# A change to a kernel

A Trainium2 kernel in raw Bass. Each change is traced through the code before it is run; then its result is given, and at the end why.

## The inputs

From the reference program:

~~~python
D_MODEL = 1024
BATCH = 1
SEQ = 256
DEPTH = 2
GRID_W = 64
CTX_LEN = 256
HEAD_DIM = 64
ROPE_THETA = 10000.0
NORM_EPS = 1e-6
NEG_INF = -1e30
SWA_HEADS = 8
SWA_KV_HEADS = 2
WINDOW = 128
BLOCK = 128
RWKV_HEADS = 8
RWKV_WIDTH = RWKV_HEADS * HEAD_DIM
DECAY_LORA = 64
AAA_LORA = 64
GATE_LORA = 128
RWKV_GN_EPS = 64e-5
DIFF_HEADS = 4
DIFF_V_DIM = 2 * HEAD_DIM
DIFF_SUBLN_EPS = 1e-5
N_BRANCHES = 3
D_FF = 2816
N_EXPERTS = 8
TOP_K = 2
D_FF_EXPERT = 3584
MOE_BLOCK = 128
N_DENSE = (DEPTH + 1) // 2
N_MOE = DEPTH // 2
SWA_Q = SWA_HEADS * HEAD_DIM
SWA_KV = SWA_KV_HEADS * HEAD_DIM
RWKV_SPLITS = (RWKV_WIDTH, RWKV_WIDTH, RWKV_WIDTH, DECAY_LORA, DECAY_LORA, AAA_LORA, AAA_LORA, GATE_LORA)
RWKV_COLS = 3 * RWKV_WIDTH + 2 * DECAY_LORA + 2 * AAA_LORA + GATE_LORA
DIFF_QK = DIFF_HEADS * 2 * HEAD_DIM
DIFF_V = DIFF_HEADS * DIFF_V_DIM
IN_SPLITS = (SWA_Q, SWA_KV, SWA_KV, RWKV_COLS, DIFF_QK, DIFF_QK, DIFF_V, N_BRANCHES * D_MODEL)
~~~

The reference program's inputs, by name, type and shape:

~~~text
x: float32 [1, 256, 1024]
c: float32 [1, 1024]
ctx: float32 [1, 256, 1024]
c_ctx: float32 [1024]
ada_w: float32 [2, 1024, 6144]
ada_b: float32 [2, 6144]
pre_mix_g: float32 [2, 1024]
post_mix_g: float32 [2, 1024]
pre_ffn_g: float32 [2, 1024]
post_ffn_g: float32 [2, 1024]
w_in: float32 [2, 1024, 7296]
swa_sink: float32 [2, 8]
rwkv_mu_prev: float32 [2, 1920]
rwkv_mu_next: float32 [2, 1920]
rwkv_w0: float32 [2, 2, 512]
rwkv_w_up: float32 [2, 2, 64, 512]
rwkv_a0: float32 [2, 2, 512]
rwkv_a_up: float32 [2, 2, 64, 512]
rwkv_g_up: float32 [2, 128, 512]
rwkv_k_k: float32 [2, 512]
rwkv_k_a: float32 [2, 512]
rwkv_r_k: float32 [2, 8, 64]
rwkv_lnx_g: float32 [2, 512]
rwkv_lnx_b: float32 [2, 512]
diff_lambda: float32 [2, 4, 64]
diff_subln_g: float32 [2, 128]
proj_swa: float32 [2, 512, 1024]
proj_rwkv: float32 [2, 512, 1024]
proj_diff: float32 [2, 512, 1024]
w_out: float32 [2, 1024, 1024]
ffn_w_gate: float32 [1, 1024, 2816]
ffn_w_up: float32 [1, 1024, 2816]
ffn_w_down: float32 [1, 2816, 1024]
router_w: float32 [1, 1024, 8]
moe_w_gate: float32 [1, 8, 1024, 3584]
moe_w_up: float32 [1, 8, 1024, 3584]
moe_w_down: float32 [1, 8, 3584, 1024]
~~~

## The kernel

This version passes the check below. Parts that the changes do not touch are left out, as marked.

~~~python
import math
from contextlib import ExitStack
import numpy as np
import concourse.bass as bass
from concourse import mybir
D = 1024
T = 512
SEQ = 256
KT = D // 128
HD = 64
CH = 64
NCH = T // CH
# ... lines 13 to 16 left out
NE = 8
SW_COLS, RW_COLS, DF_COLS = 768, 1920, 1536
C_RW = SW_COLS
# ... lines 20 to 24 left out
NEG = -1e30
VEC = {}
_at = 0
for _n, _w in [("pre_mix", 8), ("post_mix", 8), ("pre_ffn", 8), ("post_ffn", 8), ("ada_b", 48), ("mu_p", 15),
               ("mu_n", 15), ("w0", 8), ("a0", 8), ("k_k", 4), ("k_a", 4), ("r_k", 4), ("ln_g", 4), ("ln_b", 4),
               ("subln", 1)]:
    VEC[_n] = (_at, _w)
    _at += _w
VEC_L = _at
def tables():
# ... lines 35 to 38 left out
    cosT, sinT = np.zeros((128, SEQ), f), np.zeros((128, SEQ), f)
    perm, swap = np.zeros((128, 128), f), np.zeros((128, 128), f)
# ... lines 41 to 44 left out
        cosT[p], sinT[p] = np.cos(ang), np.sin(ang)
# ... lines 46 to 50 left out
    eye = np.eye(128, dtype=f)
    blk = np.kron(np.eye(2), np.full((64, 64), 1 / 64)).astype(f)
    r, c = np.arange(128)[:, None], np.arange(128)[None, :]
    band = np.concatenate([np.where(c <= r, 0, NEG), np.where(c >= r, 0, NEG)], 1).astype(f)
    r, c = (np.arange(128) % 64)[:, None], np.arange(64)[None, :]
    later = [lambda a, b: a > b, lambda a, b: a < b]
    two = lambda g: np.stack([g(0), g(1)], 1).astype(f)
    masks = [two(lambda d: later[d](c, r))]
    incl = two(lambda d: later[d](c, r) | (c == r))
    for m in (1, 2, 4, 8, 16, 32):
        masks.append(two(lambda d: ((r // (2 * m) == c // (2 * m)) & (r // m != c // m) & later[d](r, c))
                         | ((r == c) & (m > 1))))
    masks.append(two(lambda d: (r // 2 == c // 2) & later[d](c, r) | (r == c)))
# ... lines 64 to 82 stand in the diff
        self.banks, self.full, self.free = banks, full, free
        self.made = self.taken = self.due = 0
        self.jobs = {}
# ... lines 86 to 89 left out
        self.taken = self.starts[name]
# ... lines 91 to 95 left out
        self.jobs[name] = self.made
    def take(self):
        self.taken += 1
        return self.banks[(self.taken - 1) % len(self.banks)]
class Stream:
    def __init__(self, chunks, sems, slots):
        assert len(sems) == len(slots)
        self.chunks, self.sems, self.slots = chunks, sems, slots
        self.in_count = []
        total = [0] * len(sems)
        for n, parts in enumerate(chunks):
            total[n % len(sems)] += 16 * len(parts)
            self.in_count.append(total[n % len(sems)])
        self.arrived = 0
        self.released = []
    def landed(self):
        return self.sems[self.arrived % len(self.sems)], self.in_count[self.arrived]
    def arrive(self):
        self.arrived += 1
        return self.slots[(self.arrived - 1) % len(self.slots)]
    def release(self, ring):
        self.released.append((ring.full, ring.made))
# ... lines 118 to 120 left out
    def __call__(self, sem, k=1):
        self.n[sem.name] = self.n.get(sem.name, 0) + k
        return self.n[sem.name]
def trunk(nc, io, out):
# ... lines 125 to 128 left out
    AX = mybir.AxisListType
    ctx = ExitStack()
    with ctx:
        def sb(name, shape, dt=f32):
            return ctx.enter_context(nc.sbuf_tensor(name, shape, dt))
        def sem(name):
            return ctx.enter_context(nc.semaphore(name))
        HT = sb("HT", [128, KT, T])
        AT = sb("AT", [128, KT, T])
        SLOTS, SLOT = 3, 4096
        WR = sb("WR", [128, SLOTS, SLOT])
        YA = sb("YA", [128, 4, T])
        YB = sb("YB", [128, 4, T])
        YC = sb("YC", [128, 4, T])
        tab = sb("tab", [128, TAB_W])
        vec = sb("vec", [128, 2 * VEC_L + 16])
        rep = sb("rep", [128, 2, 8 + 256])
        mods = sb("mods", [128, 48, 2])
        coef = sb("coef", [128, 4, KT, 2])
        silc = sb("silc", [128, KT, 32])
        muc = sb("muc", [128, RT_TILES])
        cvec = sb("cvec", [128, 32])
        sink8, cv2 = cvec[:, 8:16], cvec[:, 16:20]
        RS = sb("RS", [128, 2, T])
# ... lines 153 to 155 left out
        sums = nrm[:, 0:12].rearrange("p (b i) -> p b i", i=3)
        h_sum, root1, root2 = (nrm[:, 12 + 4 * i:16 + 4 * i] for i in range(3))
        diag = [RS[:, i, :] for i in range(2)]
        rti = sb("rti", [128, 2, 8], u32)
        flag = sb("flag", [1, 1], mybir.dt.int32)
        AR_W = 21064
        ar = sb("ar", [128, AR_W])
        def V(l, name, i=None):
            a, w = VEC[name]
            a += l * VEC_L
            return vec[:, a:a + w] if i is None else vec[:, a + i:a + i + 1]
# ... lines 167 to 169 left out
        eye, perm, swap, blk, ones = tb("eye"), tb("perm"), tb("swap"), tb("blk"), tb("ones")
        masks = tb("masks").rearrange("p (m d c) -> p m d c", m=8, d=2)
        stacked = tb("stacked").rearrange("p (d c) -> p d c", d=2)
# ... lines 173 to 192 left out
        thw1, adin1 = HTf[:, 1536:2048], HTf[:, 2048:2560]
# ... lines 194 to 199 stand in the diff
        Ks = area(4096, 2)
# ... lines 201 to 204 left out
        late_rows = [PTb[:, i, :] for i in range(2)]
        gap_rows = [ar[:, 12800 + 512 * i:13312 + 512 * i] for i in range(2)]
# ... lines 207 to 213 stand in the diff
        MG = HT
# ... lines 215 to 228 left out
        CAP, NB = 96, 3
# ... lines 230 to 237 left out
        SQm = area(18048, KT, SEQ)
        rt = area(20096, 2, 64)
        FA = YB[:, :, :].rearrange("p j (i t) -> p (j i) t", i=2)
        Atok = YA[:, :, :].rearrange("p (b i) t -> p b (i t)", b=2)
        htmp = area(19456, 2)
        banks = [ctx.enter_context(nc.psum_tensor(f"bank{i}", [128, 512], f32))[:, :] for i in range(8)]
        A = Ring(banks[0:3], sem("a_full"), sem("a_free"))
        V_ = Ring(banks[3:6], sem("v_full"), sem("v_free"))
        S = Ring(banks[6:8], sem("s_full"), sem("s_free"))
# ... lines 247 to 253 left out
        S2 = Ring(banks[6:8], sem("s2_full"), sem("s2_free"))
        flag_ready = sem("flag_ready")
        router_in = sem("router_weights_in")
        swr_ready = sem("logit_weights_ready")
        shift_rows_ready = sem("shift_rows_ready")
# ... lines 259 to 265 stand in the diff
        stored = sem("stored")
        silc_ready = sem("silc_ready")
# ... lines 268 to 273 stand in the diff
        root_ready, diag_ready = sem("token_roots_ready"), sem("diagonals_ready")
        new_sum_ready = sem("new_residual_sum_ready")
        at_scaled = sem("at_scaled")
        at_ready = sem("at_ready")
        dve_step = sem("dve_step")
        to_pe_a = sem("act_to_pe")
        to_pe_v = sem("vector_to_pe")
        to_act = sem("vector_to_act")
# ... lines 282 to 289 left out
        operands_ready, responses_ready = sem("chunk_operands_ready"), sem("chunk_responses_ready")
# ... lines 291 to 295 left out
        def kxn(w, cols):
            return w.rearrange("(k p) n -> p k n", p=128)[:, :, cols]
        def chunk(*parts, to=chunks):
            at, res = 0, []
            for src in parts:
                n = src.shape[1] * src.shape[2]
                res.append((at, src))
                at += n
            assert at <= SLOT
            to.append(res)
# ... lines 306 to 316 stand in the diff
            chunk(small(io["rwkv_w_up"][l].rearrange("d r n -> (d r) n")),
                  small(io["rwkv_a_up"][l].rearrange("d r n -> (d r) n")), small(io["rwkv_g_up"][l]))
# ... lines 319 to 344 left out
            else:
                for e in range(NE):
                    for s_ in range(2):
                        cols = slice(0, 4 * WIDE[0]) if s_ == 0 else slice(4 * WIDE[0], EF)
                        for w in ("moe_w_gate", "moe_w_up"):
                            for k in range(0, KT, 2):
                                chunk(kxn(io[w][0, e], cols)[:, k:k + 2, :], to=expert_chunks)
                    for s_ in range(2):
                        n = WIDE[s_]
# ... lines 354 to 359 stand in the diff
                 AT[:, :, :].rearrange("p k t -> p (k t)")]
        W1 = Stream(expert_chunks, [sem(f"expert_weights_in_{i}") for i in range(len(roomy))], roomy)
        W2 = Stream(expert_chunks * 2, [sem(f"overflow_weights_in_{i}") for i in range(len(roomy))], roomy)
        landed, arrive, release = W.landed, W.arrive, W.release
# ... lines 364 to 386 left out
        def _(pe):
            seen = Seen()
            pe.wait_ge(vectors_in, 16)
# ... lines 390 to 397 stand in the diff
                    g = k % 4
# ... lines 399 to 405 stand in the diff
                pe.wait_ge(ring.free, ring.due)
                for i in range(4):
                    last = mm(bank[:, 2 * i:2 * i + 2], ada_rows(l, j)[:, 128 * i:128 * i + 128], tb("sums")[:, 0:2], True, True)
                last.then_inc(ring.full, 1)
# ... lines 410 to 428 stand in the diff
                bank = V_.claim()
                pe.wait_ge(V_.free, V_.due)
                for n, k in enumerate(order):
                    pe.wait_ge(sq_ready, seen(sq_ready))
                    g = n % 4
                    last = mm(bank[32 * g:32 * g + 32, c0:T], sw[:, 0, k, :], src[:, k, :], n < 4, n >= 4)
                last.then_inc(V_.full, 1)
                V_.done(("sums", name))
# ... lines 437 to 459 left out
            def shift_products():
                pe.wait_ge(swr_ready, seen(swr_ready))
                bank = V_.claim()
                pe.wait_ge(V_.free, V_.due)
                for k in range(KT):
                    g = k % 4
                    last = mm(bank[32 * g:32 * g + 32, 0:2], swr[:, 2, k, :], mods[:, 24 + k, :], k < 4, k >= 4)
                last.then_inc(V_.full, 1)
                V_.done()
# ... lines 469 to 474 left out
            def sums_turned(name, c0):
                pe.wait_ge(V_.free, V_.jobs[("sums", name)])
                bank = S.claim()
                pe.wait_ge(S.free, S.due)
                if name == ("mix", 1):
                    for b in range(2):
                        last = mm(bank[:, 32 * b:32 * b + 19], sum_rows[:, SEQ + 128 * b:SEQ + 128 * b + 128], logit_cols,
                                  True, True)
                for b in range(c0 // 128, 0 if name == ("mix", 1) else 4):
                    last = mm(bank[:, 4 * b:4 * b + 3], sum_rows[:, 128 * b:128 * b + 128],
                              tb("sums")[:, 3 * (b // 2):3 * (b // 2) + 3], True, True)
                last.then_inc(S.full, 1)
                S.done(("sums", name))
# ... lines 488 to 506 left out
            def recurrence_inputs(l):
# ... lines 508 to 519 left out
                pe.wait_ge(*landed())
# ... lines 521 to 526 left out
                for k in range(KT):
                    pe.wait_ge(at_ready, seen(at_ready))
                    for i in range(3):
# ... lines 530 to 536 stand in the diff
                    d, j = n // 4, n % 4
                    if j == 0:
                        pe.wait_ge(*landed())
                        w = arrive().rearrange("p (k n) -> p k n", k=KT)
                    tile(w, j, ("k", "r")[d])
                    if n == 0:
                        ada_turn(l, 4)
                        pe.wait_ge(*landed())
# ... lines 545 to 569 left out
            def recurrence(l):
# ... lines 571 to 588 left out
                def against(i, n0, n1):
                    b = i % 2
                    for n in range(n0, n1, 2):
                        two = []
                        for h in range(2):
                            two.append(V_.claim())
                            pe.wait_ge(V_.free, V_.due)
                            V_.done(("against", l, i, n + h))
                        for q in (n, n + 1):
                            for h in range(2):
                                rows = slice(64 * h, 64 * h + 64)
                                last = mm(two[h][:, 192 * (q - n):192 * (q - n) + 192].rearrange("p (n w) -> p n w", n=3),
                                          BK[b][rows, q, :], MV[rows, b, :, 64 * q:64 * q + 64], True, True)
                                if q == n + 1:
                                    last.then_inc(V_.full, 1)
# ... lines 604 to 655 left out
                def inverse_doubled(i, n):
                    X, XT = Xs[i % 2], XTs[i % 2]
# ... lines 658 to 691 left out
                for i in range(NCH):
                    for n in range(0 if i else 3, 5):
# ... lines 694 to 698 left out
                        if n == 1 and i:
# ... lines 700 to 703 left out
                            if i <= 4:
                                bank = V_.claim()
                                pe.wait_ge(V_.free, V_.due)
                                pe.wait_ge(bonus_ready, seen(bonus_ready))
# ... lines 708 to 716 stand in the diff
                                gram(i + 1)
                            against(i, 6, 8)
# ... lines 719 to 922 left out
            def merge(l):
                c0 = C0s[l]
                for j in range(KT):
# ... lines 926 to 931 left out
                    if j < 4:
# ... lines 933 to 935 left out
                        mm(bank[:, c0:T], ones, SQd[:, j, c0:T], True, True).then_inc(A.full, 1)
# ... lines 937 to 940 left out
                pe.wait_ge(*landed())
# ... lines 942 to 944 left out
                release(V_)
                pe.wait_ge(V_.free, V_.jobs[("merge", l, 2, KT - 1)])
# ... lines 947 to 956 stand in the diff
                    feature_major(w, 4, c0, A, ("wo", l, j), src=MG, beside=lambda i: summed(4 * j + i))
                    release(A)
# ... lines 959 to 966 left out
            def ffn(l):
                pe.wait_ge(*landed())
# ... lines 969 to 1020 left out
            def ranked():
                pe.wait_ge(to_pe_v, seen(to_pe_v))
                sel = [rt[:, b, 48:56] for b in range(2)]
                bank = V_.claim()
                pe.wait_ge(V_.free, V_.due)
                mm(bank[:, 0:8], tb("tri"), sel[0], True, True)
                mm(bank[:, 8:16], ones, sel[0], True, False)
                mm(bank[:, 8:16], tb("tri"), sel[1], False, True)
                mm(bank[:, 16:24], ones, sel[0], True, False)
                last = mm(bank[:, 16:24], ones, sel[1], False, True)
# ... lines 1031 to 1036 stand in the diff
                        two = [A.claim()]
# ... lines 1038 to 1043 left out
                    for b in range(2):
                        last = pe.transpose(two[b][:, 128 * (k % 4):128 * (k % 4) + 128],
# ... lines 1046 to 1055 stand in the diff
                experts(0, A, V_, S, W1, used[0])
                pe.wait_ge(flag_ready, 1)
                crowded = pe.value_load(flag[0:1, 0:1], min_val=0, max_val=1)
                with pe.If(crowded > 0):
# ... lines 1060 to 1062 left out
                    for p in (1, 2):
                        experts(p, A2, V2, S2, W2, used[1])
# ... lines 1065 to 1073 stand in the diff
                def gather(e):
# ... lines 1075 to 1105 left out
                def combine(e, piece):
                    ring = (A, V_)[e % 2]
                    pe.wait_ge(ring.free, ring.jobs[("y", p, e, 1)])
                    two = []
# ... lines 1110 to 1210 left out
                (ffn if l == 0 else moe)(l)
# ... lines 1212 to 1221 stand in the diff
            def a(ins, s, wait=False):
                own[s.name] = own.get(s.name, 0) + 1
                ins.then_inc(s, 1)
                if wait:
                    act.wait_ge(s, own[s.name])
            def f(out, in_, func, **k):
                return act.activation(out, in_, func, **k)
# ... lines 1229 to 1233 left out
            def ada_row(l, j):
                bank = A.take()
                act.wait_ge(A.full, A.taken)
                if j not in (0, 1, 4, 5, 6, 10, 11):
                    act.wait_ge(S.full, S.jobs[("turn", l, j - 2)])
                free(f(ada_rows(l, j), bank[:, :], ACT.Copy))
            def token_root(out, in_):
                a(f(out, in_, ACT.Sqrt, scale=1.0 / D, bias=cvec[:, 0:1]), root_ready)
            def both_roots(name, c0):
                b = slice(c0 // 128, 4)
                act.wait_ge(S.free, S.jobs[("sums", name)])
                token_root(root1[:, b], sums[:, b, 0])
                if name[0] == "mix":
# ... lines 1247 to 1271 stand in the diff
                act.wait_ge(V_.free, V_.jobs[("low", l, 0)])
# ... lines 1273 to 1312 left out
            def recurrence(l):
# ... lines 1314 to 1325 left out
                for i in range(NCH):
                    X, XT = Xs[i % 2], XTs[i % 2]
# ... lines 1328 to 1439 left out
            def ffn(l):
# ... lines 1441 to 1448 left out
                copies(l, 0, AT, "ffn")
            def moe(l):
# ... lines 1451 to 1457 stand in the diff
                        for b in range(2):
                            bank = A.take()
                            act.wait_ge(A.full, A.taken)
                            free(f(Atok[:, b, 128 * k - 384:128 * k + 128], bank[:, :], ACT.Copy))
# ... lines 1462 to 1475 stand in the diff
                    return ring.banks[(ring.jobs[name] - 1) % len(ring.banks)]
                for e in range(NE):
# ... lines 1478 to 1484 left out
                    if e:
                        act.wait_ge(S.full, S.jobs[("combine", p, e - 1, 1, 1)])
# ... lines 1487 to 1498 left out
        def _(dve):
            seen = Seen()
            own = {}
            chain = [dve_step]
            def v(ins, s=None, wait=True):
                s = s or chain[0]
                own[s.name] = own.get(s.name, 0) + 1
                ins.then_inc(s, 1)
                if wait:
                    dve.wait_ge(s, own[s.name])
            def vf(ins, wait=True):
                ins.then_inc(V_.free, 1)
                if wait:
                    dve.wait_ge(V_.free, V_.taken)
            TT, TS, STT = dve.tensor_tensor, dve.tensor_scalar, dve.scalar_tensor_tensor
            dve.wait_ge(vectors_in, 16)
            v(dve.memset(cvec[:, 0:1], 1e-6))
# ... lines 1516 to 1522 stand in the diff
                dve.wait_ge(ring.full, ring.taken)
                TT(mods[:, 4 * j:4 * j + 4, :], bank[:, 0:8].rearrange("p (i s) -> p i s", s=2),
                   V(l, "ada_b")[:, 4 * j:4 * j + 4].unsqueeze(2).to_broadcast([128, 4, 2]), ALU.add).then_inc(ring.free, 1)
            def coefficients(l, n):
                m, g, add = ((8, "pre_mix", 1.0), (16, "post_mix", 0.0), (32, "pre_ffn", 1.0), (40, "post_ffn", 0.0))[n]
                dve.wait_ge(S.free, S.taken)
                v(STT(coef[:, n, :, :], mods[:, m:m + 8, :], add,
                      V(l, g).unsqueeze(2).to_broadcast([128, 8, 2]), ALU.add, ALU.mult))
# ... lines 1531 to 1548 left out
            def diagonal(i, r, c0):
# ... lines 1550 to 1553 left out
                v(TT(diag[i].rearrange("p (b t) -> p b t", b=4)[:, b, :], eye.unsqueeze(1).to_broadcast([128, n, 128]),
                     r[:, b].unsqueeze(2).to_broadcast([128, n, 128]), ALU.mult), diag_ready, wait=False)
            def spread():
# ... lines 1557 to 1577 stand in the diff
                for k in range(KT):
                    dve.wait_ge(mo_copied, seen(mo_copied))
                    v(TT(HM[which][:, k, c0:T], old[:, k, c0:T], MO[:, k, c0:T], ALU.mult), hm_ready, wait=False)
            def both_norms(c0, ci, cn, old):
# ... lines 1582 to 1592 left out
                for k in range(KT):
# ... lines 1594 to 1606 left out
                    for c in halves(c0):
                        s = c.start // SEQ
                        v(STT(AT[:, k, c], HT[:, k, c], coef[:, cn, k, s:s + 1], r2[:, c], ALU.mult, ALU.mult),
                          at_scaled, wait=False)
                dve.wait_ge(at_scaled, own[at_scaled.name])
                dve.sem_inc(S.free, 1)
            def logit_weights():
                each = lambda x: x.unsqueeze(2).to_broadcast([128, KT, NE])
                v(dve.memset(swr[:, :, :, :], 0.0))
                dve.wait_ge(router_in, 16)
                v(TT(swr[:, 1, :, 16:24], rwt, each(coef[:, 2, :, 1]), ALU.mult))
                v(TT(swr[:, 0, :, 8:16], swr[:, 1, :, 16:24], each(coef[:, 1, :, 1]), ALU.mult), wait=False)
                v(dve.tensor_copy(logit_cols[:, 0:3], tb("sums")[:, 3:6]), wait=False)
                v(TT(logit_cols[:, 3:19], eye[:, 8:24], eye[:, 40:56], ALU.add))
# ... lines 1621 to 1626 stand in the diff
                dve.sem_inc(V_.free, 1)
                bank = V_.take()
                dve.wait_ge(V_.full, V_.taken)
                vf(dve.tensor_copy(shift_logits, bank[:, 0:NE]), wait=False)
            def token_logits(c0):
                bank = V_.take()
                dve.wait_ge(V_.full, V_.taken)
                vf(dve.tensor_copy(sum_rows[:, c0:T], bank[:, c0:T]), wait=False)
# ... lines 1635 to 1637 left out
                v(dve.tensor_copy(sums[:, 2:4, :], turned[:, :, 0:3]), wait=False)
                dve.tensor_copy(rt[:, :, 32:48], turned[:, :, 3:19]).then_inc(S.free, 1)
                dve.wait_ge(S.free, S.taken)
            def expert_norms():
# ... lines 1642 to 1650 left out
                def residual(k):
                    c = slice(SEQ, T)
                    v(STT(MO[:, k, c], MO[:, k, c], coef[:, 1, k, 1:2], r1[:, c], ALU.mult, ALU.mult))
                    v(TT(HT[:, k, c], RES[:, k, c], MO[:, k, c], ALU.add), h_ready, wait=False)
                bc = lambda x, n=NE: x.to_broadcast([128, 2, n])
                iota = tb("iota")[:, 0:8].unsqueeze(1).to_broadcast([128, 2, 8])
# ... lines 1657 to 1665 left out
                v(TT(rt[:, :, 26:27], rt[:, :, 17:18], rt[:, :, 16:17], ALU.subtract), lam_in, wait=False)
                for i in range(2):
                    v(dve.max_index(rti[:, i, :], rt[:, i, 16:24], rt[:, i, 0:8]))
                v(dve.tensor_copy(rt[:, :, 24:26], rti[:, :, 0:2]))
# ... lines 1670 to 1700 stand in the diff
                    ins = TS(Psel[:, e % 2, b, :], tb("iota")[:, 0:CAP], r[:, 56 + e:57 + e], r[:, 16 + e:17 + e],
                             ALU.is_equal, ALU.mult)
                    v(ins, chain[0] if b == 0 else to_pe_v, wait=False)
            def last_norm():
# ... lines 1705 to 1708 left out
                for k in range(KT):
                    x = FA[:, k, :]
                    v(STT(x, x, coef[:, 3, k, 1:2], bank[:, c], ALU.mult, ALU.mult))
                    v(TT(HT[:, k, c], HT[:, k, c], x, ALU.add), h_ready, wait=False)
# ... lines 1713 to 1815 left out
            def recurrence(l):
# ... lines 1817 to 1826 left out
                def begin_inverse(i):
                    X, XT, LT = Xs[i % 2], XTs[i % 2], LTs[i % 2]
# ... lines 1829 to 2051 left out
            def merge(l):
# ... lines 2053 to 2057 left out
                for j in range(4):
                    dve.wait_ge(A.free, marks[("dfroot", l, j)])
# ... lines 2060 to 2070 stand in the diff
                if l == 0:
# ... lines 2072 to 2074 left out
            def ffn(l):
                for n in range(FT):
# ... lines 2077 to 2079 left out
                    vf(TT(hid[:, n, :], htmp[:, n % 2, :], bank[:, :], ALU.mult), wait=False)
# ... lines 2081 to 2093 left out
            def moe(l):
                crowded = dve.value_load(flag[0:1, 0:1], min_val=0, max_val=1)
                experts(0, A, V_, S)
                with dve.If(crowded > 0):
                    chain[0] = dve_step2
                    for p in (1, 2):
                        for b in range(2):
# ... lines 2101 to 2107 stand in the diff
            def experts(p, A, V_, S):
# ... lines 2109 to 2164 left out
                combined(NE - 1, 0)
                combined(NE - 1, 1)
# ... lines 2167 to 2175 stand in the diff
                recurrence_output(l)
# ... lines 2177 to 2181 left out
        def _(pool):
            xt = io["xt"].rearrange("(k p) t -> p k t", p=128)
            pool.wait_ge(to_pool, 1)
            pool.dma_start(RES[:, :, :], xt).then_inc(reloaded, 16)
            pool.wait_ge(h_ready, 2 * KT)
            pool.dma_start(spill.rearrange("(k p) t -> p k t", p=128), HT[:, :, SEQ:T]).then_inc(spilled, 16)
# ... lines 2188 to 2191 left out
        def _(sp):
            def load(W, n):
                i = n % len(W.slots)
                for at, src in W.chunks[n]:
# ... lines 2196 to 2202 stand in the diff
                if n == W.arrived - 5:
                    sp.dma_start(rwt, kxn(io["router_w"][0], slice(0, NE))).then_inc(router_in, 16)
            for n in range(W1.arrived):
                if n < 3:
                    sp.wait_ge(*W.released[W.arrived - 3 + n])
                elif n < 5:
                    sp.wait_ge(h_ready, 3 * KT)
                elif n == 5:
                    sp.wait_ge(A.full, A.jobs["tokens_turned"])
                else:
                    sp.wait_ge(*W1.released[n - len(roomy)])
# ... lines 2214 to 2229 left out
def layout(inputs):
# ... lines 2231 to 2240 left out
    a["vectors"] = np.ascontiguousarray(np.concatenate(vs + [cc], 1))
    rep = np.concatenate([np.asarray(inputs["swa_sink"], f), np.asarray(inputs["diff_lambda"], f).reshape(2, 256)], 1)
# ... lines 2243 to 2248 stand in the diff
    from concourse.bass_utils import run_bass_kernel_spmd
    nc = bacc.Bacc("TRN2", target_bir_lowering=False, num_devices=1)
    arrays = layout(inputs)
    io = {n: nc.dram_tensor("in_" + n, a.shape, mybir.dt.float32, kind="ExternalInput").ap() for n, a in arrays.items()}
# ... lines 2253 to 2256 left out
~~~

## The check

Each version is built for the chip and then run in the instruction-level simulator with its race detector on. The run must end, and the outputs must be finite and agree with the reference within bounds. A version can fail by a data race, a semaphore race, a deadlock, NaN or inf, wrong values, a read of memory that it has not written, or a refusal by the build. The simulator fills memory that was never written with NaN and refuses most reads of bytes that still belong to an earlier tile.

## Change 1, to the kernel above

~~~diff
--- before.py
+++ after.py
@@ -64,19 +64,20 @@
     low = np.arange(128)[:, None, None] >= 64
     stacked = np.concatenate([masks[0] * low, incl, np.ones((128, 2, 64), f)], 2).reshape(128, -1)
     masks = np.concatenate([np.stack(masks, 1).reshape(128, -1), stacked], 1).astype(f)
-    return np.concatenate([eye, perm, swap, blk, np.ones((128, 128), f), cosT, sinT, band, masks,
+    return np.concatenate([eye, np.ones((128, 128), f),
+                           np.stack([np.arange(128) % 32 == i for s in range(2) for i in (0, 1 + s, 3 + s)],
+                                    1).astype(f),
+                           perm, swap, blk, cosT, sinT, band, masks,
                            np.broadcast_to(np.arange(128, dtype=f), (128, 128)),
-                           np.triu(np.ones((128, 128), f), 1),
-                           np.stack([np.arange(128) % 32 == i for s in range(2) for i in (0, 1 + s, 3 + s)],
-                                    1).astype(f)], 1)
+                           np.triu(np.ones((128, 128), f), 1)], 1)
 TAB = {}
 _at = 0
-for _n, _w in [("eye", 128), ("perm", 128), ("swap", 128), ("blk", 128), ("ones", 128), ("cos", 256), ("sin", 256),
-               ("band", 256), ("masks", 8 * 128), ("stacked", 2 * 192), ("iota", 128),
-               ("tri", 128), ("sums", 6)]:
+for _n, _w in [("eye", 128), ("ones", 128), ("sums", 6), ("perm", 128), ("swap", 128), ("blk", 128), ("cos", 256),
+               ("sin", 256), ("band", 256), ("masks", 8 * 128), ("stacked", 2 * 192), ("iota", 128), ("tri", 128)]:
     TAB[_n] = (_at, _w)
     _at += _w
 TAB_W = _at
+TAB_FIRST = TAB["perm"][0]
 M_STRICT_T, M_LEVEL, M_PAIR_T = 0, 1, 7
 class Ring:
     def __init__(self, banks, full, free):
@@ -194,6 +195,7 @@
         kktmp = [HTf[:, 2560:3072], HTf[:, 3072:3584], tail[5], tail[6]]
         sgt = [HTf[:, 0:512], HTf[:, 512:1024]]
         onesw = HTf[:, 1024:1024 + CH]
+        first_rows = [ar[:, 16384 + 512 * i:16896 + 512 * i] for i in range(2)]
         early_rows = [ar[:, 512 * i:512 * i + 512] for i in range(2)]
         input_rows = HTf[:, 3584:4096]
         Qs, Qd = area(0, 4), area(2048, 4)
@@ -207,7 +209,7 @@
         rtmp = area(12800, 2)
         SQd = area(13824, 4)
         def ada_rows(l, j):
-            return input_rows if j == 4 else (early_rows if j < 4 else late_rows if j < 10 else gap_rows)[j % 2]
+            return input_rows if j == 4 else ((early_rows if l else first_rows) if j < 4 else late_rows if j < 10 else gap_rows)[j % 2]
         rope_tiles = [Qs[:, j, :] for j in range(4)] + [Ks[:, 0, :]] + [Qd[:, j, :] for j in range(4)] + \
                      [Kd[:, j, :] for j in range(4)]
         RES = area(0, KT)
@@ -259,7 +261,7 @@
         dve_step2 = sem("dve_step2")
         used = [sem("expert_weights_used"), sem("overflow_weights_used")]
         w_in = [sem(f"weights_in_{i}") for i in range(SLOTS)]
-        vectors_in, consts_in = sem("vectors_in"), sem("consts_in")
+        vectors_in, consts_in, tables_in = sem("vectors_in"), sem("consts_in"), sem("tables_in")
         x_in = sem("x_in")
         spilled = sem("residual_spilled")
         reloaded = sem("residual_reloaded")
@@ -268,6 +270,7 @@
         coef_ready = sem("coef_ready")
         h_ready = sem("h_ready")
         sq_ready = sem("sq_ready")
+        crowded_squares_ready = sem("crowded_squares_ready")
         mo_copied = sem("mixer_output_copied")
         hm_ready = sem("residual_products_ready")
         sw_ready = sem("sum_weights_ready")
@@ -306,11 +309,11 @@
         for l in range(2):
             wi = io["w_in"][l]
             ada_chunk = lambda j, l=l: chunk(kxn(io["ada_w"][l], slice(512 * j, 512 * j + 512)))
+            rw_chunk = lambda j, wi=wi: chunk(kxn(wi, slice(C_RW + 512 * j, C_RW + min(512 * j + 512, RW_COLS))))
             if l == 0:
-                for j in range(4):
-                    ada_chunk(j)
-            rw_chunk = lambda j, wi=wi: chunk(kxn(wi, slice(C_RW + 512 * j, C_RW + min(512 * j + 512, RW_COLS))))
-            rw_chunk(3)
+                chunk(io["low_first"])
+            else:
+                rw_chunk(3)
             ada_chunk(4)
             rw_chunk(1)
             small = lambda a: a.rearrange("p (o n) -> p o n", o=1)
@@ -354,6 +357,11 @@
                         rows = io["moe_w_down"][0, e, 4 * WIDE[0] * s_:4 * WIDE[0] * s_ + 4 * n, :]
                         for c in range(n // 128):
                             chunk(rows.rearrange("(g c p) n -> p c g n", g=4, p=128)[:, c, :, :], to=expert_chunks)
+        first_chunks = []
+        for j in range(4):
+            chunk(io["ada_first"][j], to=first_chunks)
+        E = Stream(first_chunks, [sem(f"first_weights_in_{i}") for i in range(4)],
+                   [ar[:, SLOT * i:SLOT * i + SLOT] for i in range(4)])
         W = Stream(chunks, w_in, [WR[:, i, :] for i in range(SLOTS)])
         last = [WR[:, (len(chunks) - i) % SLOTS, :] for i in (3, 2, 1)]
         roomy = [last[0], last[1], last[2], ar[:, 0:SLOT], ar[:, SLOT:2 * SLOT],
@@ -390,8 +398,13 @@
             def mm(o, lhsT, rhs, first, last):
                 return pe.matmul(o, lhsT, rhs, start=first, stop=last)
             def ada_product(l, j):
-                pe.wait_ge(*landed())
-                w = arrive().rearrange("p (k n) -> p k n", k=KT)
+                first = l == 0 and j < 4
+                if first:
+                    pe.wait_ge(*E.landed())
+                    w = E.arrive().rearrange("p (k n) -> p k n", k=KT)
+                else:
+                    pe.wait_ge(*landed())
+                    w = arrive().rearrange("p (k n) -> p k n", k=KT)
                 bank = A.claim()
                 pe.wait_ge(A.free, A.due)
                 for k in range(KT):
@@ -399,7 +412,8 @@
                     last = mm(bank[32 * g:32 * g + 32, :], silc[:, k, :], w[:, k, :], k < 4, k >= 4)
                 last.then_inc(A.full, 1)
                 A.done(("ada", l, j))
-                release(A)
+                if not first:
+                    release(A)
             def ada_turn(l, j, ring=S):
                 pe.wait_ge(A.free, A.jobs[("ada", l, j)])
                 bank = ring.claim()
@@ -410,19 +424,19 @@
                 ring.done(("turn", l, j))
             def ada():
                 pe.wait_ge(silc_ready, seen(silc_ready))
+                pe.wait_ge(consts_in, 16)
                 S.start(("ada", 0))
-                for j in range(4):
-                    if j == 3:
-                        sums_turned("first", 0)
-                    ada_product(0, j)
-                    if j == 0:
-                        pe.wait_ge(consts_in, 32)
-                    else:
-                        ada_turn(0, j - 1)
-                    if j == 2:
-                        squares_summed("first", 0, AT, range(KT))
-                ada_turn(0, 3)
+                squares_summed("first", 0, AT, range(KT))
+                sums_turned("first", 0)
+                ada_product(0, 0)
                 spread("first", 0)
+                ada_turn(0, 0)
+                ada_product(0, 1)
+            def beside_low(k):
+                if k % 2 == 0 and k < 6:
+                    ada_turn(0, k // 2 + 1)
+                if k % 2 and k < 5:
+                    ada_product(0, k // 2 + 2)
             def squares_summed(name, c0, src, order):
                 if name == "first":
                     pe.wait_ge(sw_ready, seen(sw_ready))
@@ -530,7 +544,11 @@
                         last = mm(three[i], w[:, k, 128 * i:128 * i + 128], AT[:, k, :], k == 0, k == KT - 1)
                         if k == KT - 1:
                             last.then_inc(V_.full, 1)
+                    if l == 0:
+                        beside_low(k)
                 release(V_)
+                if l == 0:
+                    pe.wait_ge(tables_in, 32)
                 S.start(("inputs", l))
                 ada_product(l, 4)
                 for n in range(8):
@@ -708,9 +726,10 @@
                                 mm(bank, blk, bonus_tmp, True, True).then_inc(V_.full, 1)
                                 V_.done(("bonus", l, i - 1))
                         if n == 2:
+                            pe.wait_ge(responses_ready, seen(responses_ready))
+                            against(i, 0, 2)
                             values_turned(i)
-                            pe.wait_ge(responses_ready, seen(responses_ready))
-                            against(i, 0, 4)
+                            against(i, 2, 4)
                         if n == 3:
                             against(i, 4, 6)
                             if i < NCH - 1:
@@ -947,10 +966,10 @@
                 def summed(n):
                     if n in (2, 4, 6):
                         pair_summed(("mix", l), c0, n - 2, SQ, HM["mix"], lambda k: (("wo", l, k // 4), k % 4), l == 1)
+                    if n == 0 and l == 1:
+                        shift_products()
                     if n == 1 and l == 1:
                         shift_turned()
-                if l == 1:
-                    shift_products()
                 for j in range(2):
                     pe.wait_ge(*landed())
                     w = arrive().rearrange("p (k n) -> p k n", k=KT)
@@ -1031,6 +1050,8 @@
                 last.then_inc(V_.full, 1)
                 V_.done()
             def moe(l):
+                ada_turn(l, 10)
+                ranked()
                 two = []
                 for k in range(KT):
                     if k % 4 == 0:
@@ -1046,10 +1067,6 @@
                                             AT[:, k, SEQ + 128 * b:SEQ + 128 * b + 128], eye)
                         if k % 4 == 3:
                             last.then_inc(A.full, 1)
-                    if k == 1:
-                        ada_turn(l, 10)
-                    if k == 2:
-                        ranked()
                     if k == 4:
                         ada_turn(l, 11, V_)
                 pe.wait_ge(A.free, A.jobs["tokens_turned"])
@@ -1065,9 +1082,10 @@
                     pe.wait_ge(A2.free, A2.made)
                     pe.wait_ge(V2.free, V2.made)
                     pe.wait_ge(S2.free, S2.made)
+                    pe.wait_ge(crowded_squares_ready, KT)
                 V_.start("after_experts")
                 S.start("after_experts")
-                squares_summed("last", SEQ, SQm, range(KT))
+                squares_summed("last", SEQ, SQm, (0, 1, 4, 5, 2, 3, 6, 7))
                 sums_turned("last", SEQ)
                 spread("last", SEQ)
             def experts(p, A, V_, S, W, used):
@@ -1212,10 +1230,6 @@
         @block.scalar
         def _(act):
             seen = Seen()
-            act.dma_start(vec[:, :], io["vectors"]).then_inc(vectors_in, 16)
-            act.dma_start(tab[:, :], io["tables"]).then_inc(consts_in, 16)
-            act.dma_start(rep[:, :, :], io["repeated"]).then_inc(consts_in, 16)
-            act.dma_start(HT[:, :, :], io["xt"].rearrange("(k p) t -> p k t", p=128)).then_inc(x_in, 16)
             act.wait_ge(vectors_in, 16)
             act.wait_ge(coef_ready, 1)
             own = {}
@@ -1247,25 +1261,22 @@
                     ada_row(name[1], 11)
                 act.wait_ge(new_sum_ready, seen(new_sum_ready))
                 token_root(root2[:, b], h_sum[:, b])
-            def shifts(c0, m):
-                for k in range(KT):
+            def shifts(c0, m, tiles=range(KT)):
+                for k in tiles:
                     for s in range(c0 // SEQ, 2):
                         act.wait_ge(at_scaled, seen(at_scaled))
                         ins = f(AT[:, k, SEQ * s:SEQ * s + SEQ], AT[:, k, SEQ * s:SEQ * s + SEQ], ACT.Identity,
                                 bias=mods[:, m + k, s:s + 1])
                     a(ins, at_ready)
             def ada():
-                ada_row(0, 0)
                 act.wait_ge(x_in, 16)
-                act.wait_ge(consts_in, 32)
                 for k in range(KT):
                     a(f(AT[:, k, :], HT[:, k, :], ACT.Square), sq_ready)
-                ada_row(0, 1)
-                ada_row(0, 2)
                 act.wait_ge(S.free, S.jobs[("sums", "first")])
                 token_root(root2, sums[:, :, 0])
-                ada_row(0, 3)
-                shifts(0, 0)
+                for j in range(4):
+                    ada_row(0, j)
+                    shifts(0, 0, (2 * j, 2 * j + 1))
             def recurrence_inputs(l):
                 if l:
                     act.wait_ge(spilled, 16)
@@ -1451,7 +1462,7 @@
                 for k in range(KT):
                     act.wait_ge(h_ready, 2 * KT + k + 1)
                     a(f(AT[:, k, SEQ:T], HT[:, k, SEQ:T], ACT.Copy, scale=coef[:, 2, k, 1:2]), at_ready)
-                    if k == 0:
+                    if k == 3:
                         act.wait_ge(lam_in, seen(lam_in))
                         a(f(rt[:, :, 27:28], rt[:, :, 26:27], ACT.Exp), lam_out)
                     if k % 4 == 3:
@@ -1462,14 +1473,19 @@
                 act.wait_ge(flag_ready, 1)
                 crowded = act.value_load(flag[0:1, 0:1], min_val=0, max_val=1)
                 experts(0, A, V_, S)
+                last_squares(0, S, sq_ready)
                 with act.If(crowded > 0):
                     for p in (1, 2):
                         experts(p, A2, V2, S2)
-                act.wait_ge(to_act, seen(to_act))
-                for k in range(KT):
-                    a(f(SQm[:, k, :], FA[:, k, :], ACT.Square), sq_ready)
+                    last_squares(2, S2, crowded_squares_ready)
                 act.wait_ge(S.free, S.jobs[("sums", "last")])
                 token_root(root1[:, 2:4], sums[:, 2:4, 0])
+            def last_squares(p, S, ready):
+                for piece in range(2):
+                    for h in range(2):
+                        act.wait_ge(S.free, S.jobs[("combine", p, NE - 1, piece, h)])
+                        for k in (4 * h + 2 * piece, 4 * h + 2 * piece + 1):
+                            a(f(SQm[:, k, :], FA[:, k, :], ACT.Square), ready)
             def experts(p, A, V_, S):
                 def full(ring, name):
                     act.wait_ge(ring.full, ring.jobs[name])
@@ -1516,7 +1532,7 @@
             v(dve.memset(cvec[:, 1:2], 64e-5))
             v(dve.memset(silc[:, :, :], 0.0))
             v(dve.memset(cvec[:, 2:3], 1e-5), coef_ready)
-            dve.wait_ge(consts_in, 32)
+            dve.wait_ge(consts_in, 16)
             dve.wait_ge(x_in, 16)
             def ada_turned(l, j, ring=S):
                 bank = ring.take()
@@ -1557,21 +1573,32 @@
                 bank = S.take()
                 dve.wait_ge(S.full, S.taken)
                 return bank
+            def first_pair(j):
+                bank = S.take()
+                dve.wait_ge(S.full, S.taken)
+                two = slice(2 * j, 2 * j + 2)
+                TT(mods[:, 0:16, :].rearrange("p (m k) s -> p m k s", m=2)[:, :, two, :],
+                   bank[:, 0:8].rearrange("p (m k s) -> p m k s", m=2, s=2),
+                   V(0, "ada_b")[:, 0:16].rearrange("p (m k) -> p m k", m=2)[:, :, two].unsqueeze(3)
+                   .to_broadcast([128, 2, 2, 2]), ALU.add).then_inc(S.free, 1)
+                dve.wait_ge(S.free, S.taken)
+                v(STT(coef[:, 0, two, :], mods[:, 8 + 2 * j:10 + 2 * j, :], 1.0,
+                      V(0, "pre_mix")[:, two].unsqueeze(2).to_broadcast([128, 2, 2]), ALU.add, ALU.mult))
             def first_norm():
                 token_sums(0)
                 v(dve.tensor_copy(h_sum, sums[:, :, 0]))
                 diagonal(0, root2, 0)
-                for j in (2, 3):
-                    ada_turned(0, j)
-                coefficients(0, 0)
                 bank = spread()
-                for k in range(KT):
-                    for c in halves(0):
-                        s = c.start // SEQ
-                        v(STT(AT[:, k, c], HT[:, k, c], coef[:, 0, k, s:s + 1], bank[:, c], ALU.mult, ALU.mult),
-                          at_scaled, wait=False)
+                dve.tensor_copy(diag[1], bank[:, :]).then_inc(S.free, 1)
+                dve.wait_ge(S.free, S.taken)
+                for j in range(4):
+                    first_pair(j)
+                    for k in (2 * j, 2 * j + 1):
+                        for c in halves(0):
+                            s = c.start // SEQ
+                            v(STT(AT[:, k, c], HT[:, k, c], coef[:, 0, k, s:s + 1], diag[1][:, c], ALU.mult, ALU.mult),
+                              at_scaled, wait=False)
                 dve.wait_ge(at_scaled, own[at_scaled.name])
-                dve.sem_inc(S.free, 1)
             def halves(c0):
                 return [slice(SEQ * s, SEQ * s + SEQ) for s in range(c0 // SEQ, 2)]
             def products(c0, which, old):
@@ -1621,6 +1648,7 @@
                 v(TT(logit_cols[:, 3:19], logit_cols[:, 3:19], eye[:, 72:88], ALU.add))
                 v(TT(logit_cols[:, 3:19], logit_cols[:, 3:19], eye[:, 104:120], ALU.add), wait=False)
                 v(dve.tensor_copy(swr[:, 2, :, 8:16], rwt), swr_ready)
+            def shift_columns():
                 bank = V_.take()
                 dve.wait_ge(V_.full, V_.taken)
                 v(dve.tensor_copy(shift_rows, bank[:, 1:2].to_broadcast([128, 128])), shift_rows_ready, wait=False)
@@ -1670,31 +1698,32 @@
                 v(TT(rt[:, :, 32:40], iota, bc(rt[:, :, 24:25]), ALU.is_equal))
                 v(TT(rt[:, :, 40:48], iota, bc(rt[:, :, 25:26]), ALU.is_equal))
                 v(TT(rt[:, :, 48:56], rt[:, :, 32:40], rt[:, :, 40:48], ALU.add), to_pe_v)
-                residual(0)
                 v(TT(rt[:, :, 16:24], rt[:, :, 48:56], bc(r2), ALU.mult), wait=False)
+                for k in (0, 1):
+                    residual(k)
+                bank = V_.take()
+                dve.wait_ge(V_.full, V_.taken)
+                v(dve.tensor_copy(rt[:, :, 56:64], bank[:, 0:16].rearrange("p (b e) -> p b e", b=2)))
+                vf(dve.tensor_reduce(cvec[:, 20:21], bank[:, 16:24], AX.X, ALU.max))
+                v(TS(flag[0:1, 0:1], cvec[0:1, 20:21], float(CAP), None, ALU.is_gt), flag_ready, wait=False)
+                select(0)
+                for k in (2, 3):
+                    residual(k)
+                for k in (4, 5, 6, 7):
+                    residual(k)
+                dve.wait_ge(h_ready, own[h_ready.name])
+                dve.sem_inc(S.free, 1)
+                ada_turned(1, 10)
+                ada_turned(1, 11, V_)
+                dve.wait_ge(V_.free, V_.taken)
+                coefficients(1, 3)
                 dve.wait_ge(lam_out, seen(lam_out))
                 v(TS(rt[:, :, 28:29], rt[:, :, 27:28], 1.0, None, ALU.add))
                 v(dve.reciprocal(rt[:, :, 29:30], rt[:, :, 28:29]))
                 v(TT(rt[:, :, 30:31], rt[:, :, 29:30], rt[:, :, 27:28], ALU.mult))
                 v(TT(rt[:, :, 8:16], rt[:, :, 32:40], bc(rt[:, :, 29:30]), ALU.mult), wait=False)
                 v(TT(rt[:, :, 40:48], rt[:, :, 40:48], bc(rt[:, :, 30:31]), ALU.mult))
-                v(TT(rt[:, :, 8:16], rt[:, :, 8:16], rt[:, :, 40:48], ALU.add), wait=False)
-                for k in (1, 2, 3):
-                    residual(k)
-                ada_turned(1, 10)
-                bank = V_.take()
-                dve.wait_ge(V_.full, V_.taken)
-                v(dve.tensor_copy(rt[:, :, 56:64], bank[:, 0:16].rearrange("p (b e) -> p b e", b=2)))
-                vf(dve.tensor_reduce(cvec[:, 20:21], bank[:, 16:24], AX.X, ALU.max))
-                v(TS(flag[0:1, 0:1], cvec[0:1, 20:21], float(CAP), None, ALU.is_gt), flag_ready, wait=False)
-                select(0)
-                for k in (4, 5, 6, 7):
-                    residual(k)
-                dve.wait_ge(h_ready, own[h_ready.name])
-                dve.sem_inc(S.free, 1)
-                ada_turned(1, 11, V_)
-                dve.wait_ge(V_.free, V_.taken)
-                coefficients(1, 3)
+                v(TT(rt[:, :, 8:16], rt[:, :, 8:16], rt[:, :, 40:48], ALU.add))
             def select(e):
                 for b in range(2):
                     r = rt[:, b, :]
@@ -2060,11 +2089,13 @@
                     v(dve.reciprocal(RS[:, 1, c0:T], RS[:, 0, c0:T]), to_act)
                     ins = STT(YC[:, j, c0:T], YC[:, j, c0:T], cvec[:, 7:8], RS[:, 1, c0:T], ALU.mult, ALU.mult)
                     v(ins, dve_step if j < 3 else to_pe_v)
+                if l == 1:
+                    logit_weights()
                 for j in range(KT):
                     merged(l, 2, j, sgd8[:, j, :])
                 sum_weights(1)
                 if l == 1:
-                    logit_weights()
+                    shift_columns()
                 dve.wait_ge(reloaded, 16 * (l + 1))
                 products(c0, "mix", RES)
                 S.begin(("gap", l))
@@ -2101,7 +2132,6 @@
                             v(TS(rt[:, b, 56:64], rt[:, b, 56:64], -float(CAP), None, ALU.add))
                         experts(p, A2, V2, S2)
                     chain[0] = dve_step
-                v(dve.memset(cvec[:, 3:4], 0.0), to_act)
                 V_.begin("after_experts")
                 S.begin("after_experts")
                 last_norm()
@@ -2167,9 +2197,8 @@
                 dve.wait_ge(S.free, S.jobs[("combine", p, NE - 1, 1, 1)])
             sum_weights()
             S.begin(("ada", 0))
-            for j in range(2):
-                ada_turned(0, j)
             first_norm()
+            dve.wait_ge(tables_in, 32)
             for l in range(2):
                 recurrence_inputs(l)
                 recurrence(l)
@@ -2196,7 +2225,18 @@
                     size = src.shape[1] * src.shape[2]
                     dst = W.slots[i][:, at:at + size].rearrange("p (k n) -> p k n", k=src.shape[1])
                     sp.dma_start(dst, src).then_inc(W.sems[i], 16)
-            for n in range(W.arrived):
+            sp.dma_start(vec[:, :], io["vectors"]).then_inc(vectors_in, 16)
+            sp.dma_start(tab[:, 0:TAB_FIRST], io["tables"][:, 0:TAB_FIRST]).then_inc(consts_in, 16)
+            sp.dma_start(HT[:, :, :], io["x_first"]).then_inc(x_in, 16)
+            load(E, 0)
+            load(E, 1)
+            load(W, 0)
+            load(E, 2)
+            load(E, 3)
+            load(W, 1)
+            sp.dma_start(tab[:, TAB_FIRST:], io["tables"][:, TAB_FIRST:]).then_inc(tables_in, 16)
+            sp.dma_start(rep[:, :, :], io["repeated"]).then_inc(tables_in, 16)
+            for n in range(2, W.arrived):
                 if n >= SLOTS:
                     sp.wait_ge(*W.released[n - SLOTS])
                 load(W, n)
@@ -2243,6 +2283,11 @@
     a["repeated"] = np.ascontiguousarray(np.broadcast_to(rep[None], (128, 2, 264)))
     a["xt"] = np.ascontiguousarray(np.concatenate([np.asarray(inputs["ctx"][0]).T, np.asarray(inputs["x"][0]).T], 1))
     a["tables"] = tables()
+    by_part = lambda w: w.reshape(KT, 128, -1).transpose(1, 0, 2)
+    pairs = np.asarray(inputs["ada_w"], f)[0, :, 0:2 * D].reshape(D, 2, 4, 256).transpose(2, 0, 1, 3).reshape(4, D, 512)
+    a["ada_first"] = np.ascontiguousarray(np.stack([by_part(w) for w in pairs]))
+    a["low_first"] = np.ascontiguousarray(by_part(np.asarray(inputs["w_in"], f)[0, :, C_RW + 1536:C_RW + RW_COLS]))
+    a["x_first"] = np.ascontiguousarray(by_part(a["xt"]))
     return a
 def kernel(**inputs):
     import concourse.bacc as bacc
~~~

### Trace

1. Hunks in order.
 - Tables: column order becomes eye, ones, sums, then the rest; `TAB_FIRST` is new.
 - `first_rows` at ar[16384:17408], used by `ada_rows` for l=0, j<4.
 - Semaphores `tables_in` and `crowded_squares_ready`, and four for stream `E`, whose slots are ar[0:16384].
 - The first four ada chunks move from `W` to `E`; chunk 0 of `W` becomes `low_first`.
 - PE `ada`, `beside_low`, and `tables_in` after the low products.
 - `against`/`values_turned` order; `shift_products` moved; `ranked` earlier; last squares in a new order.
 - ACT: its four DMAs go, shifts run per pair, `last_squares` is added.
 - DVE: `first_pair`, split `shift_columns`, reordered router, earlier `logit_weights`, no final `to_act`.
 - SP loads; host layouts.

2. Tables. Widths 128+128+6 give `TAB_FIRST` = 262. The concatenation runs eye, ones, sums, perm, swap, blk, cos, sin, band, masks with stacked, iota, tri, the order of the `TAB` list. The stack expression yields six columns. The two tab DMAs are disjoint and meet at column 262. Names match bytes.

3. Host pairs. `reshape(D, 2, 4, 256).transpose(2,0,1,3)` gives chunk j 256 shift columns, then 256 scale columns. `ada_turn` writes tiles i=0..3 to bank[:, 2i:2i+2], hence (m,k,s) in bank[:, 0:8]. `first_pair` writes mods tiles 2j, 2j+1 and 8+2j, 9+2j, with the bias view shaped [128,2,2,2]. For j=3 these are 6, 7, 14, 15. The DVE reads one PSUM input and writes f32 to SBUF, which is legal. `low_first` is [128,8,384], the shape of the former chunk, and `x_first` is [128,8,512].

4. Can the low loop deadlock? Before it PE issues squares, sums, product 0, spread, turn 0, product 1.
 - k=0 needs `at_ready` 1, from pair 0 after turn 0; `beside_low(0)` then does turn 1. That needs ACT row 1, issued after shifts 0 and 1, which need only pair 0.
 - k=1 does product 2.
 - k=2 needs tile 2, from pair 1 and turn 1, already issued; it then does turn 2.
 - k=3 does product 3.
 - k=4 needs pair 2 and does turn 3.
 - k=6 needs pair 3, already turned.
 ACT row 2 waits for turn 0 and row 3 for turn 1. No cycle.

5. Does ring S count alike on both sides? PE makes sums, spread and turns 0..3, six jobs. DVE takes `token_sums`, `spread` and four `first_pair`, also six. `tensor_copy(diag[1], ...)` releases the spread bank, and its wait precedes the reads of `diag[1]`. Turn 1 reuses that bank only under `S.due`. `S.start(("inputs", l))` comes after all six.

6. Is ar[0:16384] reused while E products still read it? DVE leaves `first_norm` only after `first_pair(3)`, whose bank follows turn 3; turn 3 waits for ACT's row 3, which waits for product 3. ACT passes row 3 and then waits for `at_scaled`. Both engines' later writes follow every E read. `first_rows` reuse is guarded by the `j - 2` turn wait. The location of `sw` is left out, so it gives no finding.

7. Late constants. Before the low loop PE uses sums and ones, both inside 262 columns. DVE uses eye in `diagonal`, after `consts_in` 16. Both later wait for `tables_in` 32, one 16 for each of two DMAs, so only the full count passes. ACT has no such wait, but the printed ACT lines read neither rep nor the late tables.

8. W stream. SP loads W 0 and 1, then resumes at n=2; n=3 waits for `released[0]`. That is `release(V_)` after the low loop, in arrival order, because E products release nothing. The `last` slots follow `len(chunks)`.

9. AT per pair. Squares are consumed by PE before the sums bank fills, and DVE scales AT only after that. Each `shifts` tile takes two `at_scaled` counts, produced k by k and half by half. mods are written before those counts. Ordered.

10. Recurrence. `against(i,0,2)` still follows the `responses_ready` wait. The body of `values_turned`, its ring and its consumer are left out. Could `responses_ready` need this chunk's turned values? The printed lines do not show it, so this stays a risk.

11. Router weights. `logit_weights` now waits for `router_in` before `merged(l, 2, j)`. SP issues that DMA at n = W.arrived − 5, needing release of chunk arrived − 8. With two wo chunks and later ada chunks at the tail, this lies before the final merge product, though the chunk list is partly hidden. The coefficient calls it relies on are hidden too. `shift_products` waits for `swr_ready`, and `shift_columns` takes the bank before products are consumed; PE reaches n=0 after one tile. The V_ order is unchanged.

12. Routing. Turn 10 and `ranked` now precede the transposes. `to_pe_v` is raised from rt[:, :, 48:56] before any residual, so PE is not waiting on itself. V_ carries ranked then turn 11, taken likewise. `select(0)` reads 16:24 and 56:64, both complete through the dve_step waits. Gates rt[:, :, 8:16] are now written after `select(0)` with a wait. If another engine read them on the strength of `to_pe_v` from `select(0)`, that would race; `select` itself does not read them and the other reader is hidden. Moving `sem_inc(S.free, 1)` before `ada_turned(1, 10)` makes releases follow job order.

13. Last squares. ACT waits for each combine job's S.free, then squares tiles 0,1; 4,5; 2,3; 6,7, matching PE's order. In the crowded branch ACT's first reads of FA precede its own expert work for p=1, on which DVE's next FA writes depend. PE waits for eight `crowded_squares_ready` before reading SQm. The `to_act` increment and wait are removed together. Overlap of SQm with expert buffers rests on hidden areas.

14. Weighing. No printed line carries a fault. The riskiest new access is E filling ar[0:16384] beside recurrence storage; `first_pair(3)`'s wait on S.full after turn 3 closes it. Remaining risks are hidden placements, `values_turned` and the gate reader. The forecast is a pass.

Verdict before the run: it passes the check (chance of passing: 72 in 100).

### Result

The version passed the check. It also gave the right result on a Trainium2 chip.

## Why change 1 passed

A near version failed with a data race:

~~~text
RaceCondition: Single-core race (core 0)
READ(ar) without proper synchronization with prior op WRITE(ar) which is DVE instruction #1944, but this READ is only synchronized with DVE instructions through #1943.
Prior Instruction I-33316 : DVE TensorTensor wait:S[dve_step]>=1036 out=[dt.float32@ar_set+20104:[[21064, 128], [64, 2], [1, 8]]] in=[dt.float32@ar_set+20104:[[21064, 128], [64, 2], [1, 8]], dt.float32@ar_set+20136:[[21064, 128], [64, 2], [1, 8]]] op=AluOpType.add  update:S[dve_step]++1
[cut]
~~~

From that version to this one:

~~~diff
--- before.py
+++ after.py
@@ -1724,5 +1724,5 @@
                 v(TT(rt[:, :, 8:16], rt[:, :, 32:40], bc(rt[:, :, 29:30]), ALU.mult), wait=False)
                 v(TT(rt[:, :, 40:48], rt[:, :, 40:48], bc(rt[:, :, 30:31]), ALU.mult))
-                v(TT(rt[:, :, 8:16], rt[:, :, 8:16], rt[:, :, 40:48], ALU.add), wait=False)
+                v(TT(rt[:, :, 8:16], rt[:, :, 8:16], rt[:, :, 40:48], ALU.add))
             def select(e):
                 for b in range(2):
~~~

The risky place is the end of `expert_norms`, where the gate add now stands last. In the old order `wait=False` was harmless there. `residual(1)` followed, and its first `v(STT(...))` waited for `dve_step` at a count that included the add. The change moves the residuals and `select(0)` ahead of the gate arithmetic, so no printed wait in `expert_norms` comes after the add. Its own `v(TT(rt[:, :, 8:16], rt[:, :, 8:16], rt[:, :, 40:48], ALU.add))`, with the default `wait=True`, closes the gap.

The near version differs only in `wait=False` on that add. Its message names I-33316, a DVE add that writes ar+20104. `rt` starts at 20096, so this is columns 8 to 15, and the second input at 20136 is columns 40 to 47. A later READ was ordered only through DVE #1943, while the add is #1944: exactly one instruction short. The reader is cut from the message; a gate reader in the left-out expert code is likely.

The deciding rule comes from the message: the reader needs synchronization that includes the writer. For a reader on VectorE the Trainium skill's VectorE page agrees that the DRAIN does not make a same-engine read-after-write safe. The simulator pass settles nothing about the chip, but the separate chip run gave the right result. No chip run of the near version is shown.

The trace in hindsight. Step 12 decided it: it saw that the gates are "now written after `select(0)` with a wait", and that `select` does not read them. That wait is the sole difference from the racing version. The trace did not say that the former `wait=False` had been covered by `residual(1)`, and it named `E` filling ar[0:16384] as the riskiest access instead, with `first_pair(3)`'s wait as what closes it.

The result settles for this run the doubts of steps 10, 12 and 13, on `values_turned`, the hidden gate reader and the placement of `SQm`, and step 6's on `sw`. Steps 7, 10, 11 and 13 rested partly on left-out lines. The pass does not show whether the crowded branch ran.

To carry over. When a block ending in a write with `wait=False` is moved behind the instructions that used to follow it, find the later wait that counted that write and check that some wait still covers it before the first reader.
